# A change to a kernel

A Trainium2 kernel in Tile. Each change is traced through the code before it is run; then its result is given, and at the end why.

## The inputs

From the reference program:

~~~python
D_MODEL = 1024
BATCH = 1
SEQ = 1024
DEPTH = 1
N_MIXERS = 2
N_HYENA_LAYERS = (DEPTH + N_MIXERS - 1) // N_MIXERS
N_NA_LAYERS = DEPTH // N_MIXERS
GRID_W = 64
RMS_EPS = 1e-6
HY_SHORT_CONV = 3
HY_EMB_DIM = 33
HY_N_BANDS = (HY_EMB_DIM - 1) // 2
HY_FILTER_WIDTH = 64
HY_FAST_DECAY_PCT = 0.3
HY_SLOW_DECAY_PCT = 1.5
HY_DECAY_TARGET = 1e-2
NA_HEADS = 16
NA_HEAD_DIM = D_MODEL // NA_HEADS
NA_KH = 8
NA_KW = 16
FFN_HIDDEN = -(-8 * D_MODEL // (3 * 256)) * 256
CTX_LEN = 256
GLA_HEADS = 4
GLA_DK = 128
GLA_DV = 256
GLA_KW = GLA_HEADS * GLA_DK
GLA_VW = GLA_HEADS * GLA_DV
GATE_RANK = 16
GATE_NORM = 16.0
CHUNK = 64
ROPE_BASE = 10000.0
POOL_WINDOWS = (2, 4, 8, 16)
POOL_GROUPS = 4
POOL_W = D_MODEL
POOL_GW = POOL_W // POOL_GROUPS
EPS = 1e-6
IN_SPLITS = (GLA_KW, GLA_KW, GLA_VW, GLA_VW, GATE_RANK, GATE_RANK, POOL_W, POOL_W, D_MODEL, D_MODEL)
D_IN = 2 * GLA_KW + 2 * GLA_VW + 2 * GATE_RANK + 2 * POOL_W + 2 * D_MODEL
_drawn_inputs = setup_inputs
def setup_inputs(seed=0):
    out = dict(first_inputs(seed))
    for name, value in second_inputs(seed + 1).items():
        if name != "x":
            out[name + "_2"] = value
    return out
def setup_inputs(seed=0):
    import zlib
    import numpy as np
    out = dict(_drawn_inputs(seed))
    spreads = {}
    factors = {'norm_mix': 2.866,
     'norm_ffn': 10.955,
     'norm_final': 7.892,
     'hy_b_in': 3.208,
     'hy_conv_b': 3.071,
     'hy_f_b1': 8.0,
     'hy_f_b2': 8.0,
     'hy_f_b3': 8.0,
     'hy_f_freq': 8.0,
     'hy_decay': 3.054,
     'b_mod_2': 4.713,
     'hy_b_out': 8.0,
     'ctx_2': 3.375,
     'gla_norm_g_2': 5.334,
     'pool_scale_2': 5.01}
    for name, (base, spread) in spreads.items():
        noise = np.random.default_rng([zlib.crc32(name.encode()), seed]).standard_normal(out[name].shape)
        drawn = base * np.exp(spread * noise) if base else spread * noise
        out[name] = __import__('jax').numpy.asarray(drawn.astype(out[name].dtype))
    for name, factor in factors.items():
        out[name] = (out[name] * factor).astype(out[name].dtype)
    return out
~~~

## The kernel

This version passes the check below. Parts that the changes do not touch are left out, as marked.

~~~python
import math
from contextlib import ExitStack
import numpy as np
import concourse.bass as bass
import concourse.tile as tile
from concourse import mybir
from concourse._compat import with_exitstack
F32 = mybir.dt.float32
F32R = mybir.dt.float32r
AF = mybir.ActivationFunctionType
ALU = mybir.AluOpType
AX = mybir.AxisListType
PSUM = bass.MemoryType.PSUM
D = 1024
L = 1024
NT = 8
NF = 22
LCTX = 256
RMS_EPS = 1e-6
VECS = (
    ("norm_mix", 8), ("norm_ffn", 8), ("hy_b_in", 24), ("hy_conv_w", 72), ("hy_conv_b", 24),
    ("c_2", 8), ("c_ctx_2", 8), ("b_mod_2", 24), ("norm_g_2", 8), ("b_gate_f_2", 4),
    ("b_gate_b_2", 4), ("gla_norm_g_2", 2), ("pool_scale_2", 8),
)
VOFF = {}
_o = 0
for _n, _c in VECS:
    VOFF[_n] = (_o, _c)
    _o += _c
NVEC = _o
CFG = dict(nst=11, ydir=7, late=9, fh=2, order=("X1", "C0", "S1", "O0", "F0"), nff=(4, 4), nres=(4, 4), wr=2, hy=dict(z=4, x0=2, g=7, f=6), _=0)
LEVELS = (1, 2, 4, 8, 16, 32, 64)
SPEC = (1, 2, 3, 4, 5, 6, 7)
SIGMA = {1: -1.0, 2: -1.0, 4: -1.0, 5: -1.0, 3: 1.0, 6: 1.0, 7: 1.0}
def shape_constants():
    f64, f32 = np.float64, np.float32
    out = {}
    out["ident"] = np.eye(128, dtype=f32)
    b = np.arange(128, dtype=f64)
    j = np.arange(128, dtype=f64)
    fc = np.zeros((128, 25, 128), f64)
    ic = np.zeros((128, 25, 128), f64)
    for i, r in enumerate(SPEC):
        ang = 2.0 * np.pi * np.mod(np.outer(b, 16 * j + r), 2048) / 2048
        fc[:, 3 * i] = np.cos(ang)
        fc[:, 3 * i + 1] = np.sin(ang)
        fc[:, 3 * i + 2] = -np.sin(ang)
        sg = SIGMA[r] * 2.0 / 2048
        ic[:, 3 * i] = -sg * np.sin(ang).T
        ic[:, 3 * i + 1] = 2.0 / 2048 * np.cos(ang).T
        ic[:, 3 * i + 2] = sg * np.sin(ang).T
    h = np.arange(64, dtype=f64)
    a0 = 2.0 * np.pi * np.mod(np.outer(b, 16 * h), 2048) / 2048
# ... lines 54 to 66 left out
    out["ifftc"] = ic.reshape(128, 3200).astype(f32)
    t = np.linspace(0.0, 1.0, L, dtype=f32)[:, None]
    w = (2.0 * math.pi * np.arange(L, dtype=f32)[:, None] / L).astype(f32)
    bands = np.linspace(1e-4, 15, 16, dtype=f32)[None, :]
    feat = np.concatenate([t, np.cos(bands * w), -np.sin(bands * w)], axis=-1).astype(f32)
    back = np.concatenate([np.zeros((1, 33), f32), feat[:0:-1]], axis=0)
# ... lines 73 to 97 left out
        half = 1 << g
# ... lines 99 to 101 left out
    out["cnt"] = np.tile(1.0 / cnt.reshape(1, 64), (128, 1)).astype(f32)
    return out
class K:
    def __init__(s, ctx, tc, a):
        s.tc, s.nc, s.a, s.n, s.wp, s.pctx = tc, tc.nc, a, 0, None, None
        s.cp = ctx.enter_context(tc.tile_pool(name="cp", bufs=1))
        s.mp = ctx.enter_context(tc.tile_pool(name="mp", bufs=1))
        s.pp = ctx.enter_context(tc.tile_pool(name="pp", bufs=2, space=PSUM))
        nc = s.nc
        s.ident = s.const([128, 128], a["ident"])
        s.vec = s.const([128, NVEC], a["vecs"])
        s.ones = s.cp.tile([128, 128], F32, tag="ones", name="ones")
        nc.gpsimd.memset(s.ones, 1.0)
    def nm(s, p):
        s.n += 1
        return f"{p}{s.n}"
    def const(s, shape, src):
        n = s.nm("const")
        t = s.cp.tile(shape, F32, tag=n, name=n)
        s.nc.sync.dma_start(out=t, in_=src)
        return t
    def v(s, name, j=0, n=1):
        o = VOFF[name][0] + j
        return s.vec[:, o:o + n]
    def u(s, dt=F32, tag="y"):
        return s.wp.tile([128, 1024], dt, tag=tag, bufs=s.nu[tag], name=s.nm(tag))
    def half(s, n):
        return s.mp.tile([128, 512], F32R, tag=f"u{n}", bufs=16, name=s.nm("u"))
    def phase(s, **nu):
        if s.wp is not None:
            s.wctx.close()
        s.wctx = ExitStack()
        s.wp = s.wctx.enter_context(s.tc.tile_pool(name=s.nm("wp"), bufs=1))
        s.nu = nu
    def row(s, src, tag):
        t = s.u(tag=tag)
        s.nc.sync.dma_start(out=t, in_=src.broadcast_to((128, D)))
        return t
    def small(s, n=1, tag="sm", bufs=12):
        return s.mp.tile([128, n], F32, tag=tag, bufs=bufs, name=s.nm(tag))
    def ps(s, tag="pa"):
        pool = s.pp if tag == "pa" else s.pb
        return pool.tile([128, 1024], F32, tag=tag, bufs=2, name=s.nm(tag))
    def bank(s, tag):
        return s.pb.tile([128, 512], F32, tag=tag, bufs=2, name=s.nm(tag))
    def psum(s):
        if s.pctx is not None:
            s.pctx.close()
        s.pctx = ExitStack()
        s.pb = s.pctx.enter_context(s.tc.tile_pool(name=s.nm("pb"), bufs=2, space=PSUM))
    def wload(s, src):
        nc = s.nc
        raw = s.mp.tile([128, 1024], F32, tag="wr", bufs=CFG["wr"], name=s.nm("wr"))
        dst = raw if len(src.shape) == 2 else raw.rearrange("p (a b) -> p a b", a=src.shape[1])
        nc.sync.dma_start(out=dst, in_=src)
        h = s.mp.tile([128, 1024], F32R, tag="wh", bufs=2, name=s.nm("wh"))
        l = s.mp.tile([128, 1024], F32R, tag="wl", bufs=2, name=s.nm("wl"))
        nc.scalar.activation(h, raw, AF.Copy)
        nc.vector.tensor_tensor(l, raw, h, op=ALU.subtract)
        return h, l
    def wcols(s, w, c0):
        return s.wload(w[:, c0:c0 + 128].rearrange("(k p) c -> p k c", p=128))
    def split(s, x, tag=None):
        if tag is None:
            parts = []
            for n in range(2):
                h, l = s.half(n), s.half(n)
                xn = x[:, n * 512:n * 512 + 512]
                s.nc.scalar.activation(h, xn, AF.Copy)
                s.nc.vector.tensor_tensor(l, xn, h, op=ALU.subtract)
                parts.append((h, l))
            return [[p[i] for p in parts] for i in range(2)]
        h, l = s.u(F32R, tag), s.u(F32R, tag)
        s.nc.scalar.activation(h, x, AF.Copy)
        s.nc.vector.tensor_tensor(l, x, h, op=ALU.subtract)
        return [(x[:, 0:512], x[:, 512:1024]) for x in (h, l)]
    def mm_t(s, w, X, nk=8):
        nc = s.nc
        ps = s.ps()
        for n in range(2):
            m = slice(n * 512, n * 512 + 512)
            for k in range(nk):
                c = slice(k * 128, k * 128 + 128)
                for wi, xi in ((0, 0), (0, 1), (1, 0)):
                    nc.tensor.matmul(ps[:, m], lhsT=w[wi][:, c], rhs=X[k][xi][n],
                                     start=k == 0 and wi == 0 and xi == 0, stop=k == nk - 1 and wi == 1)
        return ps
    def mm_rows(s, X, W, t, tag="pb"):
        nc = s.nc
        ps = s.ps(tag)
        nk = len(W)
        c = slice(t % 4 * 128, t % 4 * 128 + 128)
        for k in range(nk):
            for xi, wi in ((0, 0), (0, 1), (1, 0)):
                for n in range(2):
                    m = slice(n * 512, n * 512 + 512)
                    nc.tensor.matmul(ps[:, m], lhsT=X[k][xi][t // 4][:, c], rhs=W[k][wi][n],
                                     start=k == 0 and xi == 0 and wi == 0, stop=k == nk - 1 and xi == 1)
        return ps
    def rsqrt(s, ss, n, scale):
        V = s.nc.vector
        tag = f"sm{n}"
        v, r, t = (s.small(n, tag, 6) for _ in range(3))
        i32 = mybir.dt.int32
        V.tensor_scalar(v, ss, scale, RMS_EPS, op0=ALU.mult, op1=ALU.add)
        V.tensor_scalar(t.bitcast(i32), v.bitcast(i32), 1, None, op0=ALU.logical_shift_right)
        V.tensor_scalar(r.bitcast(i32), t.bitcast(i32), -1.0, float(0x5F3759DF), op0=ALU.mult, op1=ALU.add)
        for _ in range(3):
            V.tensor_tensor(t, r, r, op=ALU.mult)
            V.scalar_tensor_tensor(t, t, -0.5, v, op0=ALU.mult, op1=ALU.mult)
            V.scalar_tensor_tensor(r, t, 1.5, r, op0=ALU.add, op1=ALU.mult)
        return r
    def rstd(s, xs, n, junk):
        ss = s.small(len(xs), f"ss{len(xs)}", 3)
        for i, x in enumerate(xs):
            s.nc.scalar.activation(junk[i], x, AF.Square, accum_out=ss[:, i:i + 1])
        return s.rsqrt(ss, len(xs), 1.0 / n)
    def halves(s):
        out = [([], []) for _ in range(8)]
        for n in range(2):
            for x in out:
                for y in x:
                    y.append(s.half(n))
        return out
    def transpose_split(s, xn, out, g, gain, shift=None):
        nc = s.nc
        G = len(xn)
        for k in range(0, 8, 2):
            ps = s.ps()
            for kk in range(2):
                for i in range(G):
                    nc.tensor.transpose(ps[:, kk * 512 + i * 128:kk * 512 + i * 128 + 128],
                                        xn[i][:, (k + kk) * 128:(k + kk) * 128 + 128], s.ident)
            for kk in range(2):
                h, l = (x[g // 4] for x in out[k + kk])
                cols = slice(g % 4 * 128, (g % 4 + G) * 128)
                src = ps[:, kk * 512:kk * 512 + G * 128]
                if shift is None:
                    nc.scalar.activation(h[:, cols], src, AF.Copy, scale=gain(k + kk))
                    nc.vector.scalar_tensor_tensor(l[:, cols], src, gain(k + kk), h[:, cols],
                                                   op0=ALU.mult, op1=ALU.subtract)
                else:
                    f = s.u(tag="w")
                    nc.scalar.activation(f[:, :G * 128], src, AF.Identity, scale=gain(k + kk), bias=shift(k + kk))
                    nc.scalar.activation(h[:, cols], f[:, :G * 128], AF.Copy)
                    nc.vector.tensor_tensor(l[:, cols], f[:, :G * 128], h[:, cols], op=ALU.subtract)
    def norm_t(s, get, gain, tag, groups=(4, 4), inplace=False):
        out = s.halves()
        g = 0
        for G in groups:
            xs = [get(t) for t in range(g, g + G)]
            junk = [s.u(tag=tag) for _ in range(G)]
            r = s.rstd(xs, D, junk)
            xn = xs if inplace else junk
            for i in range(G):
                s.nc.vector.tensor_scalar_mul(xn[i], xs[i], r[:, i:i + 1])
            s.transpose_split(xn, out, g, gain)
            g += G
        return out
    def filter_prelude(s):
        nc, a = s.nc, s.a
        fb = s.cp.tile([128, 3], F32, tag="fb", name="fb")
        fr = s.cp.tile([128, 1], F32, tag="fr", name="fr")
        for i in range(2):
            p = slice(64 * i, 64 * i + 64)
            nc.sync.dma_start(out=fb[p, :], in_=a["filt_b"])
            nc.sync.dma_start(out=fr[p, :], in_=a["hy_f_freq"].rearrange("o c -> c o"))
        frb = s.cp.tile([128, 3], F32, tag="frb", name="frb")
# ... lines 270 to 277 left out
        for i, wn in enumerate(("hy_f_w1", "hy_f_w2", "hy_f_w3")):
            rows = a[wn].shape[1]
            w = s.wp.tile([128, 128], F32, tag="fw", bufs=2, name=s.nm("fw"))
# ... lines 281 to 284 left out
            for n in range(2):
                ps = s.bank("pg")
                m = slice(n * 512, n * 512 + 512)
                nc.tensor.matmul(ps, lhsT=w, rhs=x[:, m], start=True, stop=True)
                nc.vector.tensor_scalar(arg[:, m], ps, fr, frb[:, i:i + 1], op0=ALU.mult, op1=ALU.add)
            nc.vector.tensor_scalar(k, arg, 1.0 / two_pi, magic, op0=ALU.mult, op1=ALU.add)
            nc.vector.tensor_scalar_add(k, k, -magic)
            for c in (c1, c2):
                nc.vector.scalar_tensor_tensor(arg, k, -c, arg, op0=ALU.mult, op1=ALU.add)
            nc.vector.tensor_scalar(arg, arg, pi, -pi, op0=ALU.min, op1=ALU.max)
            x = s.u(tag="f") if i < 2 else s.wp.tile([128, 1024], F32, tag="h3", bufs=1, name="h3")
            nc.scalar.activation(x, arg, AF.Sin)
        s.h3 = x
        s.wfb = []
        for i in range(2):
            t = s.wp.tile([128, 2, 128], F32, tag=f"wfb{i}", bufs=1, name=f"wfb{i}")
            nc.gpsimd.memset(t, 0.0)
            s.wfb.append(t)
        s.negt = s.wp.tile([128, 16], F32, tag="negt", bufs=1, name="negt")
        nc.sync.dma_start(out=s.negt, in_=a["negt"])
    def filter_taps(s, cg, tag="g"):
# ... lines 306 to 308 left out
        ab = s.wp.tile([128, 256], F32, tag="ab", bufs=1, name=s.nm("ab"))
        wf = s.wfb[cg % 2]
        dab = s.wp.tile([128, 2, 128], F32, tag="dab", bufs=2, name=s.nm("dab"))
# ... lines 312 to 333 left out
        ps = s.bank("pg")
# ... lines 335 to 340 left out
        sk = s.wp.tile([1, 128], F32, tag="sk", bufs=1, name=s.nm("sk"))
# ... lines 342 to 345 left out
    def radix_fwd(s, E_t, O_t, tag):
        nc = s.nc
        V = nc.vector
        k, c, t = math.sqrt(0.5), math.cos(math.pi / 8), math.tan(math.pi / 8)
        E, O = (x.rearrange("p (a c) -> p a c", a=8) for x in (E_t, O_t))
# ... lines 351 to 356 left out
        def tt(o, x, y, op):
            V.tensor_tensor(o, x, y, op=op)
        def stt(o, x, sc, y, op=ALU.add):
            V.scalar_tensor_tensor(o, x, sc, y, op0=ALU.mult, op1=op)
        A, S = ALU.add, ALU.subtract
# ... lines 362 to 393 left out
        ps = s.bank(tag).rearrange("p (r z c) -> p r z c", r=2, z=2)
# ... lines 395 to 409 left out
    def spectrum_g(s, g, tag="g"):
        nc = s.nc
        e = s.u(tag=tag)
        nc.vector.tensor_tensor(e, g[0], g[1], op=ALU.add)
        nc.vector.tensor_tensor(g[1], g[0], g[1], op=ALU.subtract)
        ys = s.radix_fwd(e, g[1], tag)
        out = [s.u(tag=tag) for _ in range(2)]
        for quarter in range(4):
            ps = s.dft_fwd(ys[quarter // 2], quarter, "pg")
            o = (quarter % 2) * 512
            nc.scalar.activation(out[quarter // 2][:, o:o + 512].rearrange("p (r z c) -> p r z c", r=2, z=2), ps, AF.Copy)
        return out
    def fft_conv(s, st, G):
        nc = s.nc
        V = nc.vector
        A, S = ALU.add, ALU.subtract
        ys = s.radix_fwd(st, st, "f")
        vt = [s.u(tag="f") for _ in range(2)]
        def half_tile():
            return s.wp.tile([128, 512], F32, tag="fh", bufs=CFG["fh"], name=s.nm("fh"))
        for quarter in range(4):
            X = s.dft_fwd(ys[quarter // 2], quarter, "pb")
# ... lines 432 to 456 left out
        def tt(o, x, y, op):
            V.tensor_tensor(o, x, y, op=op)
        def stt(o, x, sc, y, op=ALU.add):
            V.scalar_tensor_tensor(o, x, sc, y, op0=ALU.mult, op1=op)
# ... lines 461 to 463 left out
        P, M, R, T = w[:, 0:2], w[:, 2:4], w[:, 4:6], w[:, 6:8]
# ... lines 465 to 501 left out
    def short_conv(s, ps, m, tag):
        nc = s.nc
        t1 = s.u(tag=tag)
        w0, w1, w2 = (s.v("hy_conv_w", i * 24 + m) for i in range(3))
        nc.scalar.activation(t1, ps, AF.Identity, scale=w1, bias=s.cbias[:, m:m + 1])
        nc.vector.scalar_tensor_tensor(t1[:, 1:1024], ps[:, 0:1023], w0, t1[:, 1:1024], op0=ALU.mult, op1=ALU.add)
        nc.vector.scalar_tensor_tensor(t1[:, 0:1023], ps[:, 1:1024], w2, t1[:, 0:1023], op0=ALU.mult, op1=ALU.add)
        nc.vector.tensor_tensor(t1[:, 0:1024:1023], t1[:, 0:1024:1023], s.cfix[:, m], op=ALU.subtract)
        return t1
    def hyena(s):
# ... lines 512 to 515 left out
        def get(t):
            xt = s.u(tag="g" if t < 7 else "x0")
            nc.sync.dma_start(out=xt, in_=x[t * 128:t * 128 + 128, :])
            return xt
        HT = s.norm_t(get, lambda k: s.v("norm_mix", k), "z", inplace=True)
        s.cbias = s.wp.tile([128, 24], F32, bufs=1, tag="cbias", name="cbias")
        s.cfix = s.wp.tile([128, 24, 2], F32, bufs=1, tag="cfix", name="cfix")
        w = [s.v("hy_conv_w", i * 24, 24) for i in range(3)]
        b = s.v("hy_b_in", 0, 24)
        V = nc.vector
        V.tensor_tensor(s.cbias, w[0], w[1], op=ALU.add)
        V.tensor_tensor(s.cbias, s.cbias, w[2], op=ALU.add)
        V.tensor_tensor(s.cbias, s.cbias, b, op=ALU.mult)
# ... lines 529 to 533 left out
        def xv(cg):
            zz = {}
            for grp in (1, 2):
                m = grp * 8 + cg
                zz[grp] = s.short_conv(s.mm_t(s.wcols(w_in, m * 128), HT), m, "z")
            nc.gpsimd.tensor_tensor(zz[1], zz[1], zz[2], op=ALU.mult)
            ps = s.ps()
            for i in range(8):
                nc.tensor.transpose(ps[:, i * 128:i * 128 + 128], zz[1][:, i * 128:i * 128 + 128], s.ident)
            st = s.u(tag="z")
            nc.scalar.activation(st, ps, AF.Copy)
            return st
        def x0(cg):
            return s.short_conv(s.mm_t(s.wcols(w_in, cg * 128), HT), cg, "x0")
        def spec(cg):
            g, inv = s.filter_taps(cg)
            return s.spectrum_g(g), inv
        def conv(cg, st, G):
            return s.fft_conv(st, G)
        def fin(cg, y, inv, x0):
            yo = s.u(tag="f")
            nc.vector.scalar_tensor_tensor(yo, y, inv, x0, op0=ALU.mult, op1=ALU.mult)
            if cg < CFG["ydir"]:
                nc.gpsimd.dma_start(out=yT[cg * 128:cg * 128 + 128, :], in_=yo)
            else:
                Y[cg] = s.split(yo)
        s.filter_prelude()
        st = {0: xv(0)}
        fct = s.wp.tile([128, 3200], F32, tag="fc", bufs=1, name="fc")
# ... lines 563 to 565 left out
        s.ic = s.wp.tile([128, 3200], F32, tag="ic", bufs=1, name="ic")
        nc.sync.dma_start(out=s.ic, in_=a["ifftc"])
        ys, xs0, invs, Y = {}, {}, {}, {}
        seq = [(op[0], cg + int(op[1:])) for cg in range(8) for op in CFG["order"] if 0 <= cg + int(op[1:]) < 8]
        late = [e for e in seq if e[0] in "OF" and CFG["late"] <= e[1] < 7]
        seq = [e for e in seq if e not in late]
        i = seq.index(("C", 7)) + 1
        seq[i:i] = late
        if True:
            for what, c in seq:
                if what == "X" and c > 0:
                    st[c] = xv(c)
                elif what == "S" and c > 0:
                    sp[c] = spec(c)
                elif what == "C":
                    G, invs[c] = sp.pop(c)
                    ys[c] = conv(c, st.pop(c), G)
                elif what == "O":
                    xs0[c] = x0(c)
                elif what == "F":
                    fin(c, ys.pop(c), invs.pop(c), xs0.pop(c))
        for k in range(CFG["ydir"]):
            Y[k] = s.load_split(yT[k * 128:k * 128 + 128, :])
        return [Y[k] for k in range(8)]
    def load_split(s, src, tag=None, raw=None):
        nc = s.nc
        raw = s.u(tag=raw) if raw else s.mp.tile([128, 1024], F32, tag="wr", bufs=CFG["wr"], name=s.nm("wr"))
        nc.sync.dma_start(out=raw, in_=src)
        return s.split(raw, tag)
    def hyena_out(s, Y):
        nc, a = s.nc, s.a
        s.phase(x=8, y=9, w=4, c=8)
        s.psum()
        w = a["hy_w_out"][0]
        W = [s.load_split(w[k * 128:k * 128 + 128, :], "yyyycwwc"[k]) for k in range(8)]
        x = a["x"][0]
        bout = s.row(a["hy_b_out"][0:1, :], "c")
        X = []
        for t in range(8):
            xt = s.u(tag="x")
            nc.sync.dma_start(out=xt, in_=x[t * 128:t * 128 + 128, :])
            nc.gpsimd.tensor_tensor(xt, xt, bout, op=ALU.add)
            X.append(xt)
        for t in range(8):
            ps = s.mm_rows(Y, W, t, "pa" if t in (0, 1, 4, 5) else "pb")
            nc.vector.tensor_tensor(X[t], ps, X[t], op=ALU.add)
        return X
    def ffn(s, X, extra):
        nc, a = s.nc, s.a
        HT = s.norm_t(lambda t: X[t], lambda k: s.v("norm_ffn", k), "c", CFG["nff"])
        wg, wu, wd = a["ffn_w_gate"][0], a["ffn_w_up"][0], a["ffn_w_down"][0]
        def down(fs, A):
            W = [s.load_split(wd[f * 128:f * 128 + 128, :], "w") for f in fs]
            for t in range(8):
                ps = s.mm_rows(A, W, t)
                nc.vector.tensor_tensor(X[t], ps, X[t], op=ALU.add)
        prev = None
        for f0 in range(0, NF, 2):
            A = []
            for f in (f0, f0 + 1):
                pg = s.mm_t(s.wcols(wg, f * 128), HT)
                sg = s.u(tag="y")
                nc.scalar.activation(sg, pg, AF.Silu)
                pu = s.mm_t(s.wcols(wu, f * 128), HT)
                nc.vector.tensor_tensor(sg, pu, sg, op=ALU.mult)
                A.append(s.split(sg, "y"))
                if f == f0 and extra:
                    extra.pop(0)()
            if prev:
                down(*prev)
            if extra:
                extra.pop(0)()
            prev = (f0, f0 + 1), A
        down(*prev)
        return X
    def modulation(s, j, part):
        nc, a = s.nc, s.a
        V = nc.vector
        if j == 0 and part == 0:
            s.cs = s.cp.tile([128, 2, 8], F32, tag="cs", name="cs")
            for i, n in enumerate(("c_2", "c_ctx_2")):
                nc.scalar.activation(s.cs[:, i], s.v(n, 0, 8), AF.Silu)
            s.shift = s.cp.tile([128, 24, 2], F32, tag="mod", name="mod")
        if part == 0:
            s.macc = [s.u(tag="c") for _ in range(2)]
        mod, acc = s.shift, s.macc
        for k in range(4 * part, 4 * part + 4):
            raw = s.u(tag="c")
            nc.gpsimd.dma_start(out=raw, in_=a["w_mod_2"][0][k * 128:k * 128 + 128, j * D:j * D + D])
            for i in range(2):
                c = s.cs[:, i, k:k + 1]
                if k == 0:
                    V.tensor_scalar_mul(acc[i], raw, c)
                else:
                    V.scalar_tensor_tensor(acc[i], raw, c, acc[i], op0=ALU.mult, op1=ALU.add)
        if part == 0:
            return
        ps = s.ps()
        for i in range(2):
            for m in range(8):
                o = 16 * i + 2 * m
                nc.tensor.matmul(ps[:, o:o + 2], lhsT=acc[i][:, m * 128:m * 128 + 128], rhs=s.ones[:, 0:2], start=True, stop=True)
            V.tensor_tensor(mod[:, 8 * j:8 * j + 8, i], ps[:, 16 * i:16 * i + 16:2], s.v("b_mod_2", 8 * j, 8), op=ALU.add)
        if j == 1:
            s.gain = s.cp.tile([128, 8, 2], F32, tag="gain", name="gain")
            for i in range(2):
                V.scalar_tensor_tensor(s.gain[:, :, i], mod[:, 8:16, i], 1.0, s.v("norm_g_2", 0, 8),
                                       op0=ALU.add, op1=ALU.mult)
        if j == 2:
            s.gate_row = s.tc.dram_tile([1, D], F32, name="gate_row")
            nc.gpsimd.dma_start(out=s.gate_row[0].rearrange("(k p) -> p k", p=128), in_=mod[:, 16:24, 0])
    def gate_weights(s, tag):
        nc, a = s.nc, s.a
        t = s.u(tag=tag)
        nc.gpsimd.memset(t, 0.0)
        for i, d in enumerate("fb"):
            c = slice(512 * i, 512 * i + 512)
            nc.sync.dma_start(out=t[16 * i:16 * i + 16, c], in_=a[f"w_gate_up_{d}_2"][0])
            nc.sync.dma_start(out=t[32:33, c], in_=a[f"b_gate_{d}_2"][0:1])
        return t[:, 0:512], t[:, 512:1024]
    def lowrank(s, n):
        nc = s.nc
        raw = s.mp.tile([128, 1024], F32, tag="wr", bufs=CFG["wr"], name=s.nm("wr"))
        nc.gpsimd.memset(raw, 0.0)
        nc.sync.dma_start(out=raw.rearrange("p (k c) -> p k c", k=8)[:, :, 0:32],
                          in_=s.a["w_in_2"][0][:, 3072:3104].rearrange("(k p) c -> p k c", p=128))
        h = s.mp.tile([128, 1024], F32R, tag="wh", bufs=2, name=s.nm("wh"))
        l = s.mp.tile([128, 1024], F32R, tag="wl", bufs=2, name=s.nm("wl"))
        nc.scalar.activation(h, raw, AF.Copy)
        nc.vector.tensor_tensor(l, raw, h, op=ALU.subtract)
        return h, l
    def log_decay(s, ps, la, t):
        nc = s.nc
        nc.scalar.activation(t, ps, AF.Abs)
        nc.vector.tensor_scalar_min(la, ps, 0.0)
        nc.scalar.activation(t, t, AF.Exp, scale=-1.0)
        nc.scalar.activation(t, t, AF.Ln, bias=1.0)
        nc.vector.tensor_tensor(la, la, t, op=ALU.subtract)
    def context(s):
# ... lines 705 to 707 left out
        def x(k, i):
            return H[k // 4][i][k % 4 // 2][:, (k % 2) * 256:(k % 2) * 256 + 256]
# ... lines 710 to 744 left out
        def decays(i):
            ps = s.ps()
            la, tmp = s.u(tag="c"), s.u(tag="c")
            for t in range(2):
                nc.tensor.matmul(ps[:, t * 512:t * 512 + 512], lhsT=d["lr"][:, t * 128:t * 128 + 128], rhs=d["wup"][i], start=True, stop=True)
            s.log_decay(ps, la, tmp)
            pr = s.ps()
            for t in range(2):
                o = pr[:, t * 512:t * 512 + 512]
                far = t == (0 if i == 0 else 1)
                nc.tensor.matmul(o, lhsT=d["tri"][i], rhs=la[:, t * 512:t * 512 + 512], start=True, stop=not far)
                if far:
                    nc.tensor.matmul(o, lhsT=s.ones, rhs=la[:, (1 - t) * 512:(1 - t) * 512 + 512], start=False, stop=True)
            nc.scalar.activation(tmp, pr, AF.Exp, scale=1.0 / 16)
            decay.append(tmp)
        def project(g):
            ps = s.ps("pb")
            for q in range(4):
                W = s.wload(w[q * 256:q * 256 + 256, 512 + g * 512:1024 + g * 512].rearrange("(k p) c -> p k c", p=128))
                for t in range(2):
                    for kk in range(2):
                        k = 2 * q + kk
                        for xi, wi in ((0, 0), (1, 0), (0, 1)):
                            nc.tensor.matmul(ps[:, t * 512:t * 512 + 512], lhsT=x(k, xi)[:, t * 128:t * 128 + 128],
                                             rhs=W[wi][:, kk * 512:kk * 512 + 512],
                                             start=k == 0 and xi == 0 and wi == 0, stop=k == 7 and wi == 1)
            if g == 0:
                for i in range(2):
                    nc.vector.tensor_tensor(decay[i], ps, decay[i], op=ALU.mult)
            else:
                v = s.u(tag="c")
                nc.scalar.activation(v, ps, AF.Copy)
                kv.append(v)
        def states():
            s.ctx_states = s.tc.dram_tile([4, 2, 128, 256], F32, name="ctx_states")
            for i in range(2):
                ps = s.ps("pb")
                for h in range(4):
                    o = ps[:, h * 256:h * 256 + 256]
                    for t in range(2):
                        nc.tensor.matmul(o, lhsT=decay[i][:, t * 512 + h * 128:t * 512 + h * 128 + 128],
                                         rhs=kv[h // 2][:, t * 512 + (h % 2) * 256:t * 512 + (h % 2) * 256 + 256],
                                         start=t == 0, stop=t == 1)
                st = s.u(tag="c")
                nc.scalar.activation(st, ps, AF.Copy)
                nc.gpsimd.dma_start(out=s.ctx_states.rearrange("h i p c -> i p h c")[i],
                                    in_=st.rearrange("p (h c) -> p h c", h=4))
        return [inputs, gates, lambda: decays(0), lambda: decays(1), lambda: project(0), lambda: project(1),
                lambda: project(2), states]
    def residual_norm(s, X, steps):
        nc, a = s.nc, s.a
        V = nc.vector
        row = s.row(a["norm_final"].rearrange("(o d) -> o d", o=1), "w")
        s.x2 = s.tc.dram_tile([L, D], F32, name="x2")
        out = s.halves()
        g = 0
        for G in CFG["nres"]:
            ss = s.small(2 * G, f"rs{G}", 2)
            ys, junk = [], [s.u(tag="y") for _ in range(G)]
            for i in range(G):
                y = s.u(tag="y")
                x = X[g + i]
                nc.scalar.activation(junk[i], x, AF.Square, accum_out=ss[:, i:i + 1])
                V.tensor_tensor(y, x, row, op=ALU.mult)
                nc.scalar.activation(junk[i], y, AF.Square, accum_out=ss[:, G + i:G + i + 1])
                ys.append(y)
            r1 = s.rsqrt(ss[:, 0:G], G, 1.0 / D)
            q = s.small(G, f"q{G}", 4)
            V.tensor_tensor(q, r1, r1, op=ALU.mult)
            V.tensor_tensor(q, q, ss[:, G:2 * G], op=ALU.mult)
            r2 = s.rsqrt(q, G, 1.0 / D)
            V.tensor_tensor(r2, r2, r1, op=ALU.mult)
            for i in range(G):
                V.tensor_scalar_mul(junk[i], ys[i], r2[:, i:i + 1])
            s.transpose_split(junk, out, g, lambda k: s.gain[:, k, 0:1], lambda k: s.shift[:, k, 0:1])
            for i in range(G):
                V.tensor_scalar_mul(ys[i], ys[i], r1[:, i:i + 1])
                nc.gpsimd.dma_start(out=s.x2[(g + i) * 128:(g + i) * 128 + 128, :], in_=ys[i])
            g += G
            n = len(steps) if g == 8 else 1
            for _ in range(min(n, len(steps))):
                steps.pop(0)()
        return out
    def gla_setup(s, HT):
        nc, a = s.nc, s.a
        s.phase(la=2, rr=2, qk=2, v=2, lv=4, a=1, S=4, o=2, z=2, fl=2, wu=1)
        c = {}
        rope = s.wp.tile([128, 2048], F32, tag="rope", bufs=1, name="rope")
        nc.sync.dma_start(out=rope, in_=a["rope"])
        s.cos, s.sin = rope[:, 0:1024], rope[:, 1024:2048]
        s.swap = s.wp.tile([128, 128], F32, tag="swap", bufs=1, name="swap")
        nc.sync.dma_start(out=s.swap, in_=a["swap"])
        mf = s.u(tag="fl")
        nc.sync.dma_start(out=mf[:, 0:896], in_=a["masks"])
        s.mask = s.wp.tile([128, 7, 128], mybir.dt.uint32, tag="mask", bufs=1, name="mask")
        nc.vector.tensor_copy(s.mask.rearrange("p l i -> p (l i)"), mf[:, 0:896])
        s.wup = s.gate_weights("wu")
        ps = s.mm_t(s.lowrank(1024), HT)
        s.lr = s.wp.tile([128, 1024], F32, tag="lr", bufs=1, name="lr")
        nc.scalar.activation(s.lr, ps, AF.Copy)
        nc.gpsimd.memset(s.lr[32:33], 1.0)
        s.a_spill = s.tc.dram_tile([D, L], F32, name="a_spill")
    def gla_head(s, HT, h):
        nc, a = s.nc, s.a
        V, G = nc.vector, nc.gpsimd
        w = a["w_in_2"][0]
        A, S, MU = ALU.add, ALU.subtract, ALU.mult
        F = []
        for i in range(2):
            ps = s.ps()
            for n in range(2):
                nc.tensor.matmul(ps[:, n * 512:n * 512 + 512], lhsT=s.wup[i][:, h * 128:h * 128 + 128],
                                 rhs=s.lr[:, n * 512:n * 512 + 512], start=True, stop=True)
            la = s.u(tag="la")
            s.log_decay(ps, la, s.u(tag="lv"))
            F.append(la)
        qk = []
        for i in range(2):
            ps = s.mm_t(s.wcols(w, i * 512 + h * 128), HT)
            raw = s.u(tag="lv")
            nc.scalar.activation(raw, ps, AF.Copy, scale=128 ** -0.5 if i == 0 else 1.0)
            pr = s.ps("pb")
            for n in range(2):
                nc.tensor.matmul(pr[:, n * 512:n * 512 + 512], lhsT=s.swap, rhs=raw[:, n * 512:n * 512 + 512], start=True, stop=True)
            t = s.u(tag="qk")
            V.tensor_tensor(t, pr, s.sin, op=MU)
            G.tensor_tensor(raw, raw, s.cos, op=MU)
            V.tensor_tensor(t, t, raw, op=A)
            qk.append(t)
        q, k = qk
        W = [s.wload(w[j * 512:j * 512 + 512, 1024 + h * 256:1280 + h * 256].rearrange("(k p) c -> p k c", p=128))
             for j in range(2)]
        vs = []
        for g in range(2):
            ps = s.ps()
            for t in range(4):
                o = ps[:, t * 256:t * 256 + 256]
                for kk in range(8):
                    for xi, wi in ((0, 0), (0, 1), (1, 0)):
                        nc.tensor.matmul(o, lhsT=HT[kk][xi][g][:, t * 128:t * 128 + 128],
                                         rhs=W[kk // 4][wi][:, (kk % 4) * 256:(kk % 4) * 256 + 256],
                                         start=kk == 0 and xi == 0 and wi == 0, stop=kk == 7 and xi == 1)
            v = s.u(tag="v")
            nc.scalar.activation(v, ps, AF.Copy)
            vs.append(v)
        def vt(c, lo, n):
            o = (c % 4) * 256 + lo
            return vs[c // 4][:, o:o + n]
        At = s.u(tag="a")
        ps = s.ps("pb")
        for c in range(8):
            m = slice(c * 128, c * 128 + 128)
            nc.tensor.matmul(ps[:, m], lhsT=k[:, m], rhs=q[:, m], start=True, stop=True)
        nc.scalar.activation(At, ps, AF.Copy, scale=2.0)
        R = [s.u(tag="rr"), s.u(tag="rr")]
        for r in R:
            G.memset(r, 0.0)
        SC = 1.0 / 16
        for li, b in enumerate(LEVELS):
            nb = 512 // b
            def blk(x):
                return x.rearrange("p (n z b) -> p n z b", z=2, b=b)
            Ff, Fb, Rf, Rb = blk(F[0]), blk(F[1]), blk(R[0]), blk(R[1])
            Q = s.u(tag="lv")
# ... lines 909 to 911 left out
            if b > 1:
                Kt = s.u(tag="lv")
                nc.scalar.activation(blk(Kt)[:, :, 0], Rf[:, :, 0], AF.Exp, scale=SC)
                nc.scalar.activation(blk(Kt)[:, :, 1], Rb[:, :, 1], AF.Exp, scale=SC)
                V.tensor_tensor(Kt, Kt, k, op=MU)
            else:
                Kt = k
            ps = s.ps("pb")
            for c in range(8):
                m = slice(c * 128, c * 128 + 128)
                nc.tensor.matmul(ps[:, m], lhsT=Kt[:, m], rhs=Q[:, m], start=True, stop=True)
            V.copy_predicated(At.rearrange("p (c i) -> p c i", c=8),
                              s.mask[:, li:li + 1, :].broadcast_to((128, 8, 128)),
                              ps.rearrange("p (c i) -> p c i", c=8))
            def tot(x, z, j):
                return x[:, :, z, j:j + 1].broadcast_to((128, nb, b))
# ... lines 928 to 939 left out
            ps = s.ps("pb")
# ... lines 941 to 945 left out
            def sv(c):
                return st[c // 4][:, (c % 4) * 256:(c % 4) * 256 + 256]
# ... lines 948 to 950 left out
                ps = s.ps("pb")
# ... lines 952 to 970 left out
        O = []
        for e in range(2):
            ps = s.ps("pb")
# ... lines 974 to 982 left out
        ps = s.ps("pb")
# ... lines 984 to 996 left out
        rb = s.ps("pb")
# ... lines 998 to 1000 left out
        for e in range(2):
# ... lines 1002 to 1008 left out
            nc.gpsimd.dma_start(out=s.a_spill[r0:r0 + 128, :], in_=z)
    def fill(s, HT, ms, dst):
        nc = s.nc
        for m in ms:
            ps = s.mm_t(s.wcols(s.a["w_in_2"][0], 3104 + m * 128), HT)
            t = s.u(tag="fl")
            nc.scalar.activation(t, ps, AF.Copy)
            nc.scalar.dma_start(out=dst[m * 128:m * 128 + 128, :], in_=t)
    def mixer(s, HT):
        nc, a = s.nc, s.a
        V, G = nc.vector, nc.gpsimd
        A, S, MU = ALU.add, ALU.subtract, ALU.mult
        s.gla_setup(HT)
        late = s.tc.dram_tile([4 * D, L], F32, name="late")
# ... lines 1023 to 1026 left out
        def ld(src):
            t = s.u(tag="ld")
            nc.sync.dma_start(out=t, in_=src)
            return t
        def lt(j, m):
            r = j * D + m * 128
            return ld(late[r:r + 128, :])
        AT = [s.load_split(s.a_spill[k * 128:k * 128 + 128, :], "b", "ld") for k in range(8)]
        ma = s.tc.dram_tile([D, L], F32, name="ma")
        def branch_a(m):
            ps = s.mm_t(s.wcols(a["w_branch_a_2"][0], m * 128), AT)
            g = lt(2, m)
            nc.scalar.activation(g, g, AF.Sigmoid)
            V.tensor_tensor(g, ps, g, op=MU)
            nc.gpsimd.dma_start(out=ma[m * 128:m * 128 + 128, :], in_=g)
        cnt = s.wp.tile([128, 4, 2, 8], F32, tag="cnt", bufs=1, name="cnt")
        nc.sync.dma_start(out=cnt.rearrange("p g z t -> p (g z t)"), in_=a["cnt"])
        BT = []
        for g in range(4):
            half = 1 << g
            dT = []
            for e in range(2):
                r = (2 * g + e) * 128
                up = s.wp.tile([128, 1040], F32, tag="up", bufs=2, name=s.nm("up"))
# ... lines 1051 to 1054 left out
                for j in range(g + 1):
                    st = 1 << j
                    o = s.wp.tile([128, 1040], F32, tag="win", bufs=2, name=s.nm("win"))
# ... lines 1058 to 1063 left out
                for z, c0 in ((0, 0), (1, 1024 - half)):
                    tmp = s.small(8, "pe", 4)
                    V.tensor_tensor(tmp[:, 0:half], win[:, c0:c0 + half], cnt[:, g, z, 0:half], op=MU)
                    V.tensor_tensor(d[:, c0:c0 + half], tmp[:, 0:half], u[:, c0:c0 + half], op=S)
                dT.append(s.split(d, "t"))
                branch_a(2 * g + e)
            raw = s.u(tag="ld")
            nc.sync.dma_start(out=raw[:, 0:512].rearrange("p (k c) -> p k c", k=2),
                              in_=a["w_pool_2"][0, g].rearrange("(k p) c -> p k c", p=128))
            wh = s.mp.tile([128, 1024], F32R, tag="wh", bufs=2, name=s.nm("wh"))
            wl = s.mp.tile([128, 1024], F32R, tag="wl", bufs=2, name=s.nm("wl"))
            nc.scalar.activation(wh[:, 0:512], raw[:, 0:512], AF.Copy)
            V.tensor_tensor(wl[:, 0:512], raw[:, 0:512], wh[:, 0:512], op=S)
            for e in range(2):
                m = 2 * g + e
                ps = s.ps()
                for kk in range(2):
                    c = slice(kk * 256 + e * 128, kk * 256 + e * 128 + 128)
                    for wi, xi in ((0, 0), (0, 1), (1, 0)):
                        for n in range(2):
                            o = slice(n * 512, n * 512 + 512)
                            nc.tensor.matmul(ps[:, o], lhsT=(wh, wl)[wi][:, c], rhs=dT[kk][xi][n],
                                             start=kk == 0 and wi == 0 and xi == 0, stop=kk == 1 and wi == 1)
                z = lt(1, m)
                nc.scalar.activation(z, z, AF.Silu)
                V.scalar_tensor_tensor(z, ps, s.v("pool_scale_2", m), z, op0=MU, op1=MU)
                BT.append(s.split(z))
        M = []
        for m in range(8):
            ps = s.mm_t(s.wcols(a["w_branch_b_2"][0], m * 128), BT)
            g = lt(3, m)
            nc.scalar.activation(g, g, AF.Sigmoid)
            V.tensor_tensor(g, ps, g, op=MU)
            x = ld(ma[m * 128:m * 128 + 128, :])
            G.tensor_tensor(g, g, x, op=A)
            M.append(s.split(g, "b"))
        W = [s.load_split(a["w_out_2"][0][k * 128:k * 128 + 128, :], None, "ld") for k in range(8)]
        gate = s.u(tag="t")
# ... lines 1102 to 1108 left out
            V.tensor_tensor(y, ps, gate, op=MU)
            V.tensor_tensor(y, y, x, op=A)
            r = s.rstd([y], D, [x])
            V.scalar_tensor_tensor(y, y, r, fin, op0=MU, op1=MU)
            nc.sync.dma_start(out=a["out"][t * 128:t * 128 + 128, :], in_=y)
    def forward(s):
        yT = s.hyena()
        X = s.hyena_out(yT)
        steps = [lambda i=i: s.modulation(i // 2, i % 2) for i in range(6)] + s.context()
        s.ffn(X, steps[:CFG["nst"]])
        s.mixer(s.residual_norm(X, steps[CFG["nst"]:]))
@with_exitstack
def kernel_body(ctx: ExitStack, tc: tile.TileContext, a: dict):
    s = K(ctx, tc, a)
    s.forward()
    s.wctx.close()
    s.pctx.close()
_INS = [
    "x", "norm_final", "hy_w_in", "hy_f_w1", "hy_f_w2", "hy_f_w3", "hy_f_freq", "hy_f_wout", "hy_decay",
    "hy_skip", "hy_w_out", "hy_b_out", "ffn_w_gate", "ffn_w_up", "ffn_w_down", "ctx_2", "w_mod_2", "w_in_2",
    "w_gate_up_f_2", "b_gate_f_2", "w_gate_up_b_2", "b_gate_b_2", "w_pool_2", "w_branch_a_2", "w_branch_b_2",
    "w_out_2", "final_norm_g_2",
]
def kernel(**inputs):
# ... lines 1133 to 1142 left out
    for name, arr in host.items():
        arrays[f"in_{name}_dram"] = arr
        aps[name] = nc.dram_tensor(f"in_{name}_dram", arr.shape, mybir.dt.from_np(arr.dtype), kind="ExternalInput").ap()
    out = nc.dram_tensor("out_0_dram", (1, L, D), F32, kind="ExternalOutput").ap()
# ... lines 1147 to 1152 left out
~~~

## The check

Each version is built for the chip and then run in the instruction-level simulator with its race detector on. The run must end, and the outputs must be finite and agree with the reference within bounds. A version can fail by a data race, a semaphore race, a deadlock, NaN or inf, wrong values, a read of memory that it has not written, or a refusal by the build. The simulator fills memory that was never written with NaN and refuses most reads of bytes that still belong to an earlier tile. Tile gives a tile its slot at its first write; tiles of one tag take their slots in the order in which the code first writes them, while other ready work may be reordered; a deadlock over slots is found when the kernel is built. The race detector takes semaphore waits and drains, with what follows from them, as order. Queue order serves between TensorE's matmuls and transposes, except in the row-tile case below; on another engine it does not order a compute instruction's write after an earlier compute instruction's read, whatever the distance. It also counts as data races, when nothing orders them, two engines on one PSUM bank and 32-partition quadrant, reads included; two matmuls from different row tiles of one tiling mode into one bank and quadrant; and two Pool instructions in which different Q7 cores both read or both write the same 16 partitions, the cores being counted from each operand's start partition. A wait on an engine's compute instruction covers its earlier compute instructions. Most reads of SBUF or PSUM bytes last written under another tensor's name are refused, padding included.

## Change 1, to the kernel above

~~~diff
--- before.py
+++ after.py
@@ -28,7 +28,7 @@
     VOFF[_n] = (_o, _c)
     _o += _c
 NVEC = _o
-CFG = dict(nst=11, ydir=7, late=9, fh=2, order=("X1", "C0", "S1", "O0", "F0"), nff=(4, 4), nres=(4, 4), wr=2, hy=dict(z=4, x0=2, g=7, f=6), _=0)
+CFG = dict(nst=9, nst2=10, ydir=7, late=9, fh=2, order=("X1", "C0", "S1", "O0", "F0"), nff=(4, 4), nres=(4, 4), wr=2, hy=dict(z=4, x0=2, g=7, f=6), _=0)
 LEVELS = (1, 2, 4, 8, 16, 32, 64)
 SPEC = (1, 2, 3, 4, 5, 6, 7)
 SIGMA = {1: -1.0, 2: -1.0, 4: -1.0, 5: -1.0, 3: 1.0, 6: 1.0, 7: 1.0}
@@ -175,10 +175,10 @@
         s.nc.scalar.activation(h, x, AF.Copy)
         s.nc.vector.tensor_tensor(l, x, h, op=ALU.subtract)
         return [(x[:, 0:512], x[:, 512:1024]) for x in (h, l)]
-    def mm_t(s, w, X, nk=8):
-        nc = s.nc
-        ps = s.ps()
-        for n in range(2):
+    def mm_t(s, w, X, nk=8, halves=(0, 1), ps=None):
+        nc = s.nc
+        ps = ps or s.ps()
+        for n in halves:
             m = slice(n * 512, n * 512 + 512)
             for k in range(nk):
                 c = slice(k * 128, k * 128 + 128)
@@ -216,13 +216,10 @@
         for i, x in enumerate(xs):
             s.nc.scalar.activation(junk[i], x, AF.Square, accum_out=ss[:, i:i + 1])
         return s.rsqrt(ss, len(xs), 1.0 / n)
-    def halves(s):
-        out = [([], []) for _ in range(8)]
-        for n in range(2):
-            for x in out:
-                for y in x:
-                    y.append(s.half(n))
-        return out
+    def halves(s, out, n):
+        for x in out:
+            for y in x:
+                y.append(s.half(n))
     def transpose_split(s, xn, out, g, gain, shift=None):
         nc = s.nc
         G = len(xn)
@@ -241,12 +238,14 @@
                     nc.vector.scalar_tensor_tensor(l[:, cols], src, gain(k + kk), h[:, cols],
                                                    op0=ALU.mult, op1=ALU.subtract)
                 else:
-                    f = s.u(tag="w")
+                    f = s.u(tag="y")
                     nc.scalar.activation(f[:, :G * 128], src, AF.Identity, scale=gain(k + kk), bias=shift(k + kk))
                     nc.scalar.activation(h[:, cols], f[:, :G * 128], AF.Copy)
                     nc.vector.tensor_tensor(l[:, cols], f[:, :G * 128], h[:, cols], op=ALU.subtract)
     def norm_t(s, get, gain, tag, groups=(4, 4), inplace=False):
-        out = s.halves()
+        out = [([], []) for _ in range(8)]
+        for n in range(2):
+            s.halves(out, n)
         g = 0
         for G in groups:
             xs = [get(t) for t in range(g, g + G)]
@@ -610,17 +609,18 @@
             ps = s.mm_rows(Y, W, t, "pa" if t in (0, 1, 4, 5) else "pb")
             nc.vector.tensor_tensor(X[t], ps, X[t], op=ALU.add)
         return X
-    def ffn(s, X, extra):
+    def ffn(s, X, steps, after):
         nc, a = s.nc, s.a
         HT = s.norm_t(lambda t: X[t], lambda k: s.v("norm_ffn", k), "c", CFG["nff"])
         wg, wu, wd = a["ffn_w_gate"][0], a["ffn_w_up"][0], a["ffn_w_down"][0]
-        def down(fs, A):
-            W = [s.load_split(wd[f * 128:f * 128 + 128, :], "w") for f in fs]
-            for t in range(8):
+        def weights(fs):
+            return [s.load_split(wd[f * 128:f * 128 + 128, :], "w") for f in fs]
+        def down(A, W, ts=range(8)):
+            for t in ts:
                 ps = s.mm_rows(A, W, t)
                 nc.vector.tensor_tensor(X[t], ps, X[t], op=ALU.add)
         prev = None
-        for f0 in range(0, NF, 2):
+        for f0 in range(0, NF - 2, 2):
             A = []
             for f in (f0, f0 + 1):
                 pg = s.mm_t(s.wcols(wg, f * 128), HT)
@@ -629,15 +629,34 @@
                 pu = s.mm_t(s.wcols(wu, f * 128), HT)
                 nc.vector.tensor_tensor(sg, pu, sg, op=ALU.mult)
                 A.append(s.split(sg, "y"))
-                if f == f0 and extra:
-                    extra.pop(0)()
+                if f == f0 and steps:
+                    steps.pop(0)()
             if prev:
-                down(*prev)
-            if extra:
-                extra.pop(0)()
+                down(prev[1], weights(prev[0]))
+            if steps:
+                steps.pop(0)()
             prev = (f0, f0 + 1), A
-        down(*prev)
-        return X
+        down(prev[1], weights(prev[0]))
+        fs = NF - 2, NF - 1
+        A = [[[None, None], [None, None]] for _ in fs]
+        W = None
+        for n in range(2):
+            m = slice(n * 512, n * 512 + 512)
+            for i, f in enumerate(fs):
+                pg = s.mm_t(s.wcols(wg, f * 128), HT, halves=(n,))
+                y = s.u(tag="y")
+                sg = y[:, 0:512]
+                nc.scalar.activation(sg, pg[:, m], AF.Silu)
+                pu = s.mm_t(s.wcols(wu, f * 128), HT, halves=(n,))
+                nc.vector.tensor_tensor(sg, pu[:, m], sg, op=ALU.mult)
+                hl = s.u(F32R, "y")
+                h, l = hl[:, 0:512], hl[:, 512:1024]
+                nc.scalar.activation(h, sg, AF.Copy)
+                nc.vector.tensor_tensor(l, sg, h, op=ALU.subtract)
+                A[i][0][n], A[i][1][n] = h, l
+            W = W or weights(fs)
+            down(A, W, range(4 * n, 4 * n + 4))
+            after(n)
     def modulation(s, j, part):
         nc, a = s.nc, s.a
         V = nc.vector
@@ -791,23 +810,22 @@
                                     in_=st.rearrange("p (h c) -> p h c", h=4))
         return [inputs, gates, lambda: decays(0), lambda: decays(1), lambda: project(0), lambda: project(1),
                 lambda: project(2), states]
-    def residual_norm(s, X, steps):
+    def residual_norm(s, X):
         nc, a = s.nc, s.a
         V = nc.vector
-        row = s.row(a["norm_final"].rearrange("(o d) -> o d", o=1), "w")
         s.x2 = s.tc.dram_tile([L, D], F32, name="x2")
-        out = s.halves()
-        g = 0
-        for G in CFG["nres"]:
+        out = [([], []) for _ in range(8)]
+        G = 4
+        def step(n):
+            g = n * G
+            s.halves(out, n)
+            row = s.row(a["norm_final"].rearrange("(o d) -> o d", o=1), "y")
             ss = s.small(2 * G, f"rs{G}", 2)
-            ys, junk = [], [s.u(tag="y") for _ in range(G)]
-            for i in range(G):
-                y = s.u(tag="y")
-                x = X[g + i]
+            ys, junk = X[g:g + G], [s.u(tag="y") for _ in range(G)]
+            for i, x in enumerate(ys):
                 nc.scalar.activation(junk[i], x, AF.Square, accum_out=ss[:, i:i + 1])
-                V.tensor_tensor(y, x, row, op=ALU.mult)
-                nc.scalar.activation(junk[i], y, AF.Square, accum_out=ss[:, G + i:G + i + 1])
-                ys.append(y)
+                V.tensor_tensor(x, x, row, op=ALU.mult)
+                nc.scalar.activation(junk[i], x, AF.Square, accum_out=ss[:, G + i:G + i + 1])
             r1 = s.rsqrt(ss[:, 0:G], G, 1.0 / D)
             q = s.small(G, f"q{G}", 4)
             V.tensor_tensor(q, r1, r1, op=ALU.mult)
@@ -820,11 +838,7 @@
             for i in range(G):
                 V.tensor_scalar_mul(ys[i], ys[i], r1[:, i:i + 1])
                 nc.gpsimd.dma_start(out=s.x2[(g + i) * 128:(g + i) * 128 + 128, :], in_=ys[i])
-            g += G
-            n = len(steps) if g == 8 else 1
-            for _ in range(min(n, len(steps))):
-                steps.pop(0)()
-        return out
+        return out, step
     def gla_setup(s, HT):
         nc, a = s.nc, s.a
         s.phase(la=2, rr=2, qk=2, v=2, lv=4, a=1, S=4, o=2, z=2, fl=2, wu=1)
@@ -849,15 +863,6 @@
         V, G = nc.vector, nc.gpsimd
         w = a["w_in_2"][0]
         A, S, MU = ALU.add, ALU.subtract, ALU.mult
-        F = []
-        for i in range(2):
-            ps = s.ps()
-            for n in range(2):
-                nc.tensor.matmul(ps[:, n * 512:n * 512 + 512], lhsT=s.wup[i][:, h * 128:h * 128 + 128],
-                                 rhs=s.lr[:, n * 512:n * 512 + 512], start=True, stop=True)
-            la = s.u(tag="la")
-            s.log_decay(ps, la, s.u(tag="lv"))
-            F.append(la)
         qk = []
         for i in range(2):
             ps = s.mm_t(s.wcols(w, i * 512 + h * 128), HT)
@@ -872,6 +877,15 @@
             V.tensor_tensor(t, t, raw, op=A)
             qk.append(t)
         q, k = qk
+        F = []
+        for i in range(2):
+            ps = s.ps("pb")
+            for n in range(2):
+                nc.tensor.matmul(ps[:, n * 512:n * 512 + 512], lhsT=s.wup[i][:, h * 128:h * 128 + 128],
+                                 rhs=s.lr[:, n * 512:n * 512 + 512], start=True, stop=True)
+            la = s.u(tag="la")
+            s.log_decay(ps, la, s.u(tag="lv"))
+            F.append(la)
         W = [s.wload(w[j * 512:j * 512 + 512, 1024 + h * 256:1280 + h * 256].rearrange("(k p) c -> p k c", p=128))
              for j in range(2)]
         vs = []
@@ -1115,8 +1129,13 @@
         yT = s.hyena()
         X = s.hyena_out(yT)
         steps = [lambda i=i: s.modulation(i // 2, i % 2) for i in range(6)] + s.context()
-        s.ffn(X, steps[:CFG["nst"]])
-        s.mixer(s.residual_norm(X, steps[CFG["nst"]:]))
+        HT, norm = s.residual_norm(X)
+        def after(n):
+            norm(n)
+            for step in steps[CFG["nst"]:CFG["nst2"]] if n == 0 else steps[CFG["nst2"]:]:
+                step()
+        s.ffn(X, steps[:CFG["nst"]], after)
+        s.mixer(HT)
 @with_exitstack
 def kernel_body(ctx: ExitStack, tc: tile.TileContext, a: dict):
     s = K(ctx, tc, a)
~~~

### Trace

1. The hunks, in order.
   - `CFG`: `nst` 11 to 9, new `nst2=10`.
   - `mm_t`: `halves` and `ps` parameters; a call may fill one bank of a "pa" tile.
   - `halves`: appends 16 tiles of tag `u{n}` for one n.
   - `transpose_split`: `f` moves from tag "w" to tag "y".
   - `norm_t`: builds `out` itself.
   - `ffn`: the loop stops two f short. The last pair runs by token half, with `hl` tiles in "y", one `W` in "w", and `after(n)`.
   - `residual_norm`: returns `out, step`, works in place on `X`, `row` in "y".
   - `gla_head`: the `F` block moves after q and k, its PSUM tile from "pa" to "pb".
   - `forward`: new order of the steps.

2. Step list. `modulation` gives indices 0 to 5; `context` returns inputs 6, gates 7, decays(0) 8, decays(1) 9, project(0..2) 10 to 12, states 13. `steps[:9]` runs in `ffn`; the loop takes 10 trips with two pops each, so all nine are drained by the fifth trip, at the same places as before. `after(0)` runs `steps[9:10]`, decays(1); `after(1)` runs 10 to 13. No step is lost or repeated, and `decay` and `kv` are appended in the old order. `s.shift` and `s.gain` come from indices 0 to 3, well before `norm(0)`; the lambdas look them up at call time.

3. Coverage of f. `range(0, NF - 2, 2)` gives f0 = 0, 2, ..., 18. Trip 0 has no `prev`; trip 9 adds (16,17); `down(prev[1], weights(prev[0]))` after the loop adds (18,19); `fs` is (20,21). Each f enters once.

4. Halves of the tail. For n=0, `m` is columns 0 to 511 and `mm_t` uses `X[k][xi][0]`; `pg[:, m]` and `pu[:, m]` read only the written bank. `h` and `l` are [128,512]. `mm_rows` takes `X[k][xi][t // 4][:, c]`; for t in 0..3 that is `A[i][xi][0]`, set by then; for t in 4..7 it is index 1. Does any call meet a None? `range(4 * n, 4 * n + 4)` excludes it. The unwritten right half of `y` is never read.

5. Are X[0..3] final when `norm(0)` runs? Pairs up to (18,19) are added for all t, and (20,21) for t 0 to 3 just before `after(0)`. The n=1 `down` adds to X[4..7] only, so the in-place `V.tensor_tensor(x, x, row, op=ALU.mult)` spoils no later sum. The `Square` of x on ScalarE precedes that write, and Tile's tracking of the tile puts a wait between them. In the end `ys[i]` is x·row·r1, as the former separate y was; `junk` takes `ys·r2` before that scaling. The same-index in-place fp32 writes have no shifted overlap, the case the Trainium skill's VectorE page warns about.

6. Tag "u0"/"u1", 16 slots each. The `ffn` HT fills all 32. `step(0)` wants 16 new u0 tiles while HT's u1 tiles are still needed. Does an old u0 tile have a later reader? The n=1 calls use `halves=(1,)` and read `X[k][xi][1]` alone, so the last u0 readers are the n=0 matmuls, earlier in code. `step(1)` takes u1 after the n=1 matmuls. `x[g // 4]` is index 0 for g=0 and index 1 for g=4, matching the appends. No cycle here.

7. Tag "y", 9 slots. Loop: prev 4, new A 4, one `sg`: 9, as before. Tail n=0: `y`, `hl`, `y`, `hl`, at most 4, after prev is freed by the post-loop `down`. `step(0)`: row 1, junk 4, then eight `f` in sequence; the n=0 `hl` tiles have no reader after `down(A, W, range(0,4))`. So 5 stay live and 4 slots rotate for `f`; each `f` ends at its own `l` write, whose u0 slot is free by step 6. Then n=1 repeats. Every first write in code order finds a slot that only earlier instructions must free.

8. Tag "w", 4 slots. `W = W or weights(fs)` holds all four from n=0 through the n=1 `down`. Would anything between ask for a fifth? `row` and `f` have both left "w" for "y"; that closes it in the printed code. `decays` asks for "c" only.

9. Tag "c", 8 slots. The order of c tiles is unchanged: decays(0), decays(1), two `v`, then `st`. No new c user lies between. Where `d["lr"]`, `d["wup"]`, `d["tri"]` live is in left-out lines of `context`. They formerly survived a complete f product, its "y" split and a `down` between decays(0) and decays(1); the new interval adds the five remaining loop trips, the post-loop `down`, the n=0 tail, and `norm(0)` with its u0, row, junk, `f` and small tiles. Nothing printed gives a conflict.

10. Small tiles. Each `step` uses `sm4` six times: v, r, t for r1 and again for r2; six slots. r1 remains live to the last scaling, then everything is free for `step(1)`. `rs4` has 2, `q4` 4. Same demand per group as before.

11. PSUM. "pa" and "pb" take two tiles of two banks each, eight banks. A half-filled tile starts its own bank with `start=k == 0 and ...`, so `first_mm` covers that whole bank, as the Trainium skill's PSUM page describes. In `gla_head`, `F` in "pb" sits after the rotary `pr` tiles and before `At`'s; each is read and finished before the next but one. ScalarE's `Abs` and VectorE's `min` both read that tile, and Tile's bank tracking serializes them as it did under "pa".

12. `gla_head` order. `F` is first read in the `LEVELS` loop, after its new place. "lv" has 4 slots: two `raw`, then two temporaries, all short-lived. "la" and "qk" tiles of the previous head have only earlier readers. This one holds.

13. Operands and space. `tensor_tensor(sg, pu[:, m], sg)` has one PSUM input. F32R views of `hl` are sliced like the old split. Pools keep their sizes; `row` merely changes tag. `x2` is created before `ffn` and written in both steps before `mixer`.

14. Weighing. The riskiest new access is the write of new u0 tiles while `ffn` still runs; it is closed by `halves=(n,)` and the n order. Next is the y budget, closed by `f` releasing within each transposed pair. The residual risk is the hidden `context` tiles. The forecast is that the version passes.

Verdict before the run: it passes the check (chance of passing: 88 in 100).

### Result

The version passed the check.

## Why change 1 passed

A near version deadlocked:

~~~text
DeadlockException: Deadlock detected!
Tile w1201_9115 (needed by I-9116, InstDMACopy from kernel.py::138) is waiting for a slot of tag 'w' of pool 'wp638' (bufs=4); all of that tag's slots are held by w1176_9033, w1177_9034, w1179_9039, w1180_9040.
Tile wh1241_9333 (needed by I-9335, InstActivation from kernel.py::159) is waiting for a slot of tag 'wh' of pool 'mp' (bufs=2); all of that tag's slots are held by wh1231_9265, wh1236_9298.
Tile wr1296_9605 (needed by I-9606, InstDMACopy from kernel.py::156) is waiting for a slot of tag 'wr' of pool 'mp' (bufs=2); all of that tag's slots are held by wr1240_9331, wr1245_9364.
[cut]
~~~

From that version to this one:

~~~diff
--- before.py
+++ after.py
@@ -239,5 +239,5 @@
                                                    op0=ALU.mult, op1=ALU.subtract)
                 else:
-                    f = s.u(tag="w")
+                    f = s.u(tag="y")
                     nc.scalar.activation(f[:, :G * 128], src, AF.Identity, scale=gain(k + kk), bias=shift(k + kk))
                     nc.scalar.activation(h[:, cols], f[:, :G * 128], AF.Copy)
@@ -820,5 +820,5 @@
             g = n * G
             s.halves(out, n)
-            row = s.row(a["norm_final"].rearrange("(o d) -> o d", o=1), "w")
+            row = s.row(a["norm_final"].rearrange("(o d) -> o d", o=1), "y")
             ss = s.small(2 * G, f"rs{G}", 2)
             ys, junk = X[g:g + G], [s.u(tag="y") for _ in range(G)]
~~~

The fragile place is tag "w", which `s.phase(x=8, y=9, w=4, c=8)` gives four slots. `W = W or weights(fs)` fills all four (h and l for two f) and keeps them until the n=1 `down`. Between lies `after(0)`, which runs `norm(0)`.

The near version took `row` and `f` from "w" there. Its message shows `w1201_9115`, needed by I-9116, an InstDMACopy, waiting while w1176_9033, w1177_9034, w1179_9039 and w1180_9040 hold the tag. Line 138 is the DMA in `row`, so the waiter is `row`; four `mm_rows` tiles and sixteen half tiles account for the name numbers between w1180 and w1201, so the holders are `W`. The n=1 `down` that would free them comes later in code. The n=1 products likely queue behind the transposes for "pa" slots, and the transposes need `junk`, which needs `row`. The "wh" and "wr" waits are likely consequences.

Here `row = s.row(..., "y")` and `f = s.u(tag="y")` leave "w" to `W`. Tag "y" has nine slots, and the n=0 tiles in it have no reader after `down(A, W, range(0, 4))`. Moving only one of the two is not run; `f` alone in "w" would meet the same four holders.

In the original kernel both sat in "w" safely because `residual_norm` ran after the last `down`. The rule, from the code and the message: a tile asked for between the first write and the last read of a full tag's holders can never get a slot if the last read of every one of those holders itself waits, by data or by slot order, on the tile. No program was built from the near version, so no chip is involved.

The trace in hindsight. The forecast was right. Step 8 decided it: all four "w" slots stay with `W` through the n=1 `down`, and `row` and `f` have left the tag. Step 7 supplies the other half, the room in "y".

One false count, in step 7: "So 5 stay live and 4 slots rotate for `f`". The last reader of `row` is `V.tensor_tensor(x, x, row, op=ALU.mult)`, before any `f`, so 4 `junk` tiles stay live and 5 slots remain. The conclusion stands.

Step 9 rested on left-out lines of `context`; the pass settles that no slot cycle arises there.

To carry over. When a phase is moved between the two uses of tiles that are kept across it, check that it asks for no tile of the tag that those kept tiles fill, and that its new tag has slots which only earlier instructions must free.
